# A change to a kernel

A Trainium2 kernel in raw Bass. Each change is traced through the code before it is run; then its result is given, and at the end why.

## The inputs

From the reference program:

~~~python
D_MODEL = 1024
BATCH = 1
SEQ = 1024
DEPTH = 1
M_HEADS = 4
M_V_DIM = 128
M_QK_DIM = 64
M_CHUNK = 64
A_HEADS = 8
A_HEAD_DIM = 64
WINDOWS = (128, 512, 2048)
DILATIONS = (1, 4, 16)
ROT_DIM = A_HEAD_DIM // 4
ROPE_THETA = 500000.0
MIX_WIDTH = M_HEADS * M_V_DIM + A_HEADS * A_HEAD_DIM
IN_SPLITS = (M_HEADS * M_QK_DIM, M_HEADS * M_QK_DIM, M_HEADS * M_V_DIM, M_HEADS * M_V_DIM,
             4 * M_HEADS, A_HEADS * A_HEAD_DIM, A_HEADS * A_HEAD_DIM, A_HEADS * A_HEAD_DIM)
IN_COLS = sum(IN_SPLITS)
D_FF = 2816
N_MOD = 9
HALF_STEP = 0.5
EPS = 1e-6
NEG_INF = -1e30
DEPTH_2 = 2
HEAD_DIM = 64
ATTN_W = D_MODEL // 2
N_Q_HEADS = ATTN_W // HEAD_DIM
N_KV_HEADS = N_Q_HEADS // 4
GQA_GROUP = N_Q_HEADS // N_KV_HEADS
KV_W = N_KV_HEADS * HEAD_DIM
CONV_W = D_MODEL // 4
CONV_HEADS = CONV_W // HEAD_DIM
CONV_K = 3
FFT_W = D_MODEL // 4
FFT_GROUP_DIM = 64
FFT_GROUPS = FFT_W // FFT_GROUP_DIM
MIX_W = ATTN_W + CONV_W + FFT_W
IN_W = sum(IN_SIZES)
GRID_W = 64
def setup_inputs(seed=0):
    out = dict(first_inputs(seed))
    for name, value in second_inputs(seed + 1).items():
        if name != "x":
            out[name + "_2"] = value
    return out
def setup_inputs(seed=0):
    import zlib
    import numpy as np
    out = dict(_drawn_inputs(seed))
    spreads = {}
    factors = {'g_ffn1': 8.0,
     'g_mix': 7.952,
     'g_q': 8.0,
     'g_k': 8.0,
     'g_mh': 51.436,
     'g_ffn2': 8.0,
     'g_final': 2.763,
     'b_ada_2': 8.0,
     'q_gain_2': 8.0,
     'k_gain_2': 8.0,
     'ln_b_2': 3.898}
    for name, (base, spread) in spreads.items():
        noise = np.random.default_rng([zlib.crc32(name.encode()), seed]).standard_normal(out[name].shape)
        drawn = base * np.exp(spread * noise) if base else spread * noise
        out[name] = __import__('jax').numpy.asarray(drawn.astype(out[name].dtype))
    for name, factor in factors.items():
        out[name] = (out[name] * factor).astype(out[name].dtype)
    return out
~~~

## The kernel

This version passes the check below. Parts that the changes do not touch are left out, as marked.

~~~python
from contextlib import ExitStack
import numpy as np
import concourse.bass as bass
from concourse import mybir
F32 = mybir.dt.float32
F32R = mybir.dt.float32r
ALU = mybir.AluOpType
ACT = mybir.ActivationFunctionType
AX = mybir.AxisListType
P = 128
S = 1024
D = 1024
KT = D // P
ST = S // P
HALF = 512
# ... lines 16 to 19 left out
FF_GROUPS = (2,) * 9 + (4,)
FF_START = tuple(2 * g for g in range(10)) + (22,)
# ... lines 22 to 24 left out
NS = 2
RAW = 2
EARLY = 8
BLK = 2048
M_HEADS, M_QK, M_V = 4, 64, 128
# ... lines 30 to 56 left out
        self.sem, self.owner, self.step, self.latest = sem, owner, step, latest
        self.value, self.count, self.dry = {}, 0, True
    def mark(self, *event):
        self.count += self.step
        self.value[event] = self.count
        self.latest[self.owner] = (self.sem, self.count)
        return self.sem, self.step
    def at(self, *event):
        if self.dry:
            return self.sem, self.value.get(event, 1)
        return self.sem, self.value[event]
    def now(self):
        return self.sem, self.count
class Idle:
    def then_inc(self, sem, n):
        return self
    def wait_ge(self, sem, n):
        return self
# ... lines 75 to 82 left out
        self.full = psum[:, 2 * i:2 * i + 2, :].rearrange("p a b -> p (a b)")
        self.half = [psum[:, 2 * i + h, :] for h in range(2)]
class Pairs:
    def __init__(self, psum):
        self.pairs = [Pair(psum, i) for i in range(4)]
        self.of, self.place = {}, {}
        self.begin()
    def begin(self):
        self.turn, self.kept, self.until = 0, set(), [None] * 8
    def wait_for(self, e, banks):
        waits = []
        for b in banks:
            if self.until[b] is not None and self.until[b] not in waits:
                waits.append(self.until[b])
        for before, which in waits:
            e.wait_ge(*before.at(*which))
    def take(self, e, key, emptied, *event):
        self.turn += self.turn % 2
        while self.turn // 2 % 4 in self.kept:
            self.turn += 2
        i = self.turn // 2 % 4
# ... lines 104 to 109 stand in the diff
        return self.pairs[i]
    def take_bank(self, e, key, emptied, *event):
        while self.turn // 2 % 4 in self.kept:
            self.turn += 1
        b = self.turn % 8
        self.turn += 1
        self.wait_for(e, (b,))
        self.until[b] = (emptied, event)
        self.of[key] = self.pairs[b // 2].half[b % 2]
# ... lines 119 to 124 left out
        self.until[b] = (emptied, event)
        self.of[key] = self.pairs[b // 2].half[b % 2]
# ... lines 127 to 134 left out
class Blocks:
    def __init__(self, plan, entry, chunk_end):
        self.plan, self.entry, self.chunk_end = plan, entry, chunk_end
        self.index = {tag: n for n, (_, _, _, tag) in enumerate(plan)}
        self.at, self.due = 0, []
    def finish(self):
        while self.due:
            self.chunk_end(*self.due.pop(0))
    def step(self):
        kind, _, _, tag = self.plan[self.at]
        if kind == "ada" and tag[2] == 0:
            self.finish()
        for part in range(parts_of(tag)):
            self.entry(self.at, part)
        if kind == "ada" and tag[2] == KT // 2 - 1:
            self.due.append(tag[:2])
        self.at += 1
        return kind
    def prepare_x(self):
        while self.plan[self.at][0] == "ada":
            self.step()
        self.entry(self.at, 0)
    def prepare_y(self):
        if parts_of(self.plan[self.at][3]) == 2:
            self.entry(self.at, 1)
        self.at += 1
    def prepare(self):
        while self.at < len(self.plan) and self.step() == "ada":
            pass
    def get(self, tag):
        self.finish()
        n = self.index[tag]
        while self.at <= n:
            self.step()
        if all(kind == "ada" for kind, _, _, _ in self.plan[n + 1:self.at]):
            self.prepare()
        return n
    def drain_ada(self):
        while self.at < len(self.plan) and self.plan[self.at][0] == "ada":
            self.step()
            self.finish()
def step(pending):
    for g in list(pending):
        try:
            next(g)
        except StopIteration:
            pending.remove(g)
def steps(generator, n=99):
    for _ in range(n):
# ... lines 184 to 191 left out
    for _ in prepare(0):
# ... lines 193 to 229 left out
def make_plan(ins):
    plan = []
    ada = [(0, i, kp) for i in range(N_ADA1) for kp in range(4)] + \
          [(l, i, kp) for l in (1, 2) for i in range(N_ADA2) for kp in range(4)]
    def plan_ada(n):
        for _ in range(min(n, len(ada))):
            l, i, kp = ada.pop(0)
# ... lines 237 to 266 left out
        for i, (heads, half) in enumerate(OUT2_BLOCKS):
            plan.append(("w", columns(ins["w_out_2"][l][4 * heads:4 * heads + 4], half, HALF), (4, HALF), ("out2", l, i)))
    return plan
def memory(nc, ctx):
    t = Box()
    def sb(name, shape, dt, scope):
        return scope.enter_context(nc.sbuf_tensor(name, shape, dt))
# ... lines 274 to 277 left out
    t.psum = ctx.enter_context(nc.psum_tensor("psum", [P, 8, HALF], F32))
    t.x = sb("x", [P, KT, S], F32, ctx)
    t.vec = sb("vec", [P, NVEC], F32, ctx)
    t.mats = sb("mats", [P, 2 * P], F32, ctx)
    t.mod1 = sb("mod1", [P, N_ADA1 * KT], F32, ctx)
    t.mod2 = sb("mod2", [P, 2 * N_ADA2 * KT], F32, ctx)
    t.cs = sb("cs", [P, KT], F32, ctx)
    t.cols = sb("cols", [P, 80], F32, ctx)
    t.ln = sb("norm_cols", [P, ST, 2, 9], F32, ctx)
    t.acc = sb("ada_acc", [P, D], F32, ctx)
    t.one = sb("one", [P, 1], F32, ctx)
    t.eps = sb("eps", [P, 3], F32, ctx)
    t.sq = sb("sq", [P, S], F32, ctx)
    t.sqh = [t.sq[:, h * HALF:(h + 1) * HALF] for h in range(2)]
# ... lines 292 to 296 left out
    def gap(name, size, scope):
        sb(f"{name}_gap", [P, size // 4], F32, scope)
# ... lines 299 to 303 left out
    for n in (1, 2):
        f = t.ffn[n] = Box()
        with ExitStack() as sc:
            back = halves(f"h{n}b", sc)
            with ExitStack() as over:
                m = f.norm = Box()
# ... lines 310 to 316 stand in the diff
            with ExitStack() as over:
                f.copies = [sb(f"copy{n}_{i}", [P, 2 * S], F32, over) for i in range(A_SLOTS)]
            f.ah, f.al = [], []
            for i in range(A_SLOTS):
                f.ah.append(sb(f"a{n}_hi{i}", [P, S], F32R, sc))
                f.al.append(sb(f"a{n}_lo{i}", [P, S], F32R, sc))
# ... lines 323 to 334 left out
        m.mats = sb(f"{name}_mats", [P, 2 * P], F32, scope)
# ... lines 336 to 366 left out
        m.qk = [sb(f"ml_{n}", [P, S], F32, sc) for n in ("q0", "q1")] + [None, None]
        m.C = sb("ml_C", [P, 2, ST, M_V + 1], F32, sc)
        m.nb = rings("ml_minus_M", 2, [P, ST, P], F32, sc)
        m.qw = [sb("ml_qw0", [P, S], F32, sc)]
        m.qk[3] = sb("ml_k1", [P, S], F32, sc)
# ... lines 372 to 377 left out
        m.qk[2] = sb("ml_k0", [P, S], F32, sc)
        m.colsB = sb("ml_colsB", [P, ST, P], F32, sc)
        gap("ml_2", 512, sc)
        m.hs = rings("ml_hs", 2, [P, ST, M_V], F32, sc)
        m.dn = rings("ml_den", 2, [P, 12], F32, sc)
        m.ss = sb("ml_ss", [P, 3, ST], F32, sc)
# ... lines 384 to 388 left out
        m.mats = sb("ml_mats", [P, 3 * P], F32, sc)
# ... lines 390 to 428 left out
        m.acc = sb(f"{name}_acc", [P, S], F32, scope)
# ... lines 430 to 491 left out
def scratch(nc):
# ... lines 493 to 501 left out
    d.mix = nc.dram_tensor("mix_scratch", [KT, P, S], F32).ap()
# ... lines 503 to 507 left out
def program_of(nc, ctx, ins, out):
    t, d = memory(nc, ctx), scratch(nc)
    ps = Pairs(t.psum)
    plan = make_plan(ins)
    latest, point, signals = {}, {}, []
    def signal(name, owner, step=1):
        signals.append(Signal(ctx.enter_context(nc.semaphore(name)), owner, step, latest))
        return signals[-1]
    def loaded(name, owner, n):
        return [signal(f"{name}{i}", owner, 16) for i in range(n)]
    def here(me, name):
# ... lines 519 to 525 stand in the diff
    x_turned, z_turned = signal("x_turned", "PE"), signal("z_turned", "PE")
    ml_masked, w_sums, ml_scaled = (signal(n, "Pool") for n in ("ml_masked", "w_sums", "ml_scaled"))
    cs_done, w_hi, squared, guessed = (signal(n, "ACT") for n in ("cs_done", "w_hi", "squared", "guessed"))
    h_hi, gate_silu, a_hi, rope_act = (signal(n, "ACT") for n in ("h_hi", "gate_silu", "a_hi", "rope_act"))
    out_hi, staged, exped, num_hi = (signal(n, "ACT") for n in ("out_hi", "staged", "exped", "num_hi"))
    half_res, mix_hi, copied = (signal(n, "ACT") for n in ("half_res", "mix_hi", "copied"))
    ml_act, conv_act, four_act = (signal(n, "ACT") for n in ("ml_act", "conv_act", "four_act"))
    ln_squares, ln_z, ln_h, ln_hi, x_tok = (signal(n, "ACT") for n in ("ln_squares", "ln_z", "ln_h", "ln_hi", "x_tok"))
    ready, w_done, mod = (signal(n, "DVE") for n in ("ready", "w_done", "mod"))
    norm, scaled, h_lo, gated, a_lo = (signal(n, "DVE") for n in ("norm", "scaled", "h_lo", "gated", "a_lo"))
# ... lines 536 to 538 left out
    mix_lo, ml_dve, conv_dve, four_dve = (signal(n, "DVE") for n in ("mix_lo", "ml_dve", "conv_dve", "four_dve"))
# ... lines 540 to 546 left out
    ml_qk, ml_v = loaded("ml_qk_in", "SP", 4), loaded("ml_v_in", "SP", 2)
    w_stored, ml_w_in = signal("ml_inter_stored", "SP", 16), loaded("ml_inter_in", "SP", 4)
# ... lines 549 to 554 left out
    st_stored = loaded("st_stored", "POOL", 4)
# ... lines 556 to 560 left out
    mean1024, ident = t.mats[:, 0:P], t.mats[:, P:2 * P]
    cols, sqh = t.cols, t.sqh
    def vc(name, i=0, n=1):
        return t.vec[:, VEC[name][0] + i:VEC[name][0] + i + n]
# ... lines 565 to 577 left out
    def raw_of(n):
        size = int(np.prod(plan[n][2]))
        return (t.early[n] if n < EARLY else t.raw[n % RAW])[:, 0:size]
    def landed(n):
        return (early_in[n] if n < EARLY else w_in[n % RAW]).at(n)
    place, part_before, turn, small, first, order_ = {}, {}, 0, 0, 0, []
    for n, (kind, _, shape, tag) in enumerate(plan):
        for part in range(parts_of(tag) if kind == "w" else 0):
# ... lines 586 to 588 left out
            if parts_of(tag) == 1:
                if tag[0] == "gu" and tag[2] == 0:
                    first = turn
                elif tag[0] == "down" and tag[3] == 0:
                    turn = first
                at_, size = turn * BLK, int(np.prod(shape))
                turn = 1 - turn
# ... lines 596 to 600 left out
            over = [key for key, a, b in order_ if a < at_ + size and at_ < b]
# ... lines 602 to 604 left out
    t.mix1.at.mask = t.raw[first_out1 % RAW][:, 0:1920]
# ... lines 606 to 612 left out
    def gated_weights(n):
        tag = plan[n][3]
        return tag[0] == "out2" and OUT2_BLOCKS[tag[2]][1] == 1
    def part_split(n, part):
        tag = plan[n][3]
# ... lines 618 to 623 stand in the diff
        return plan[n][3] in (("out1", 1), ("out2", 0, 0), ("out2", 0, 1), ("out2", 1, 0), ("out2", 1, 1))
    def block_at(tag):
        return next(b for b, entry in enumerate(plan) if entry[3] == tag)
# ... lines 627 to 649 left out
    def scale_col(l, k):
        return cols[:, (24, 64)[l] + k:(24, 64)[l] + k + 1]
    def shift_col(l, k):
        return t.mod2[:, l * N_ADA2 * KT + k:l * N_ADA2 * KT + k + 1]
    def mod_cols(layer, i):
# ... lines 655 to 661 stand in the diff
            for j in range(KT):
                mm = e.transpose(p.full[:, j * P:(j + 1) * P], t.acc[:, j * P:(j + 1) * P], ident)
            mm.then_inc(*ada_turned.mark(layer, i))
# ... lines 665 to 668 left out
        def tile(bank, m, h, n, whi, wlo, hi, lo, width=256, order=None, ready_at=None, ends=(True, True)):
# ... lines 670 to 774 left out
        def gemm_rows(p, key, half, whi, wlo, h, ready_at=None, between=None, block_end=None):
# ... lines 776 to 893 left out
        def proj1():
# ... lines 895 to 917 left out
            for b in PROJ_ORDER[6:]:
                n_, whi, wlo = block(("in1", b))
                for mm_ in range(2 if b < 12 else 1):
# ... lines 921 to 928 left out
                    if b == 11 and mm_ == 0:
                        while rows:
                            step(rows)
                        ml_early()
                if b == 6:
                    while pending:
                        step(pending)
# ... lines 936 to 941 stand in the diff
            e.wait_ge(*ml_qk[2 + pr].at(2 + pr))
            for c in range(ST):
                mm = e.transpose(p.full[:, c * P:(c + 1) * P], m.qk[2 + pr][:, c * P:(c + 1) * P], ident)
            mm.then_inc(*ml_pe.mark("k", pr))
        def ml_early():
            ml_keys(0)
            p = ps.take(e, ("ml dec",), ml_dve, "dec")
            e.wait_ge(*ml_const.at("tabs"))
            e.wait_ge(*ml_dve.at("decays"))
# ... lines 951 to 956 stand in the diff
            part = slice(lo, lo + 64)
            qt, kt = m.qk[pr], m.qk[2 + pr]
            if h == 2:
                ml_keys(1)
            if h % 2 == 0:
                yield
            for dr in range(2):
# ... lines 964 to 970 stand in the diff
                    e.wait_ge(*ml_dve.at("ones"))
                    for j in range(j0, min(j0 + 4, ST - 1)):
                        c = j if dr == 0 else ST - 1 - j
                        mm = e.matmul(p.full[part, (j % 4) * 256:(j % 4) * 256 + M_V + 1], m.kw[dr][:, c, :],
                                      m.v1[c // 4][:, c % 4, h, :], start=True, stop=True)
                    mm.then_inc(*ml_pe.mark("kv", h, j0, dr))
                    yield
            p = ps.take(e, ("ml s", h), ml_dve, "S", h, 1)
            e.wait_ge(*ml_qk[pr].at(pr))
# ... lines 980 to 984 left out
        def ml_outputs(h):
            m = t.ml
            i, pr, lo = h % 2, h // 2, 64 * (h % 2)
# ... lines 988 to 997 stand in the diff
                        local = e.matmul(to, m.E[i][dr][:, c, :], m.v1[c // 4][:, c % 4, h, :], start=True, stop=False)
                        inter = e.matmul(to, m.qw[dr][part, c * P:(c + 1) * P], m.C[part, dr, j, :], start=False, stop=True)
                    local.then_inc(*ml_pe.mark("l", h, dr, c0))
                    inter.then_inc(*ml_pe.mark("i", h, dr, c0))
# ... lines 1002 to 1015 left out
        def attention(name, mix, kv_of, a, masked, early=()):
# ... lines 1017 to 1020 left out
            def scores(u):
                hd, i = u // ST, u % ST
                kv = kv_of(hd)
# ... lines 1024 to 1043 left out
            def times_v(w, part):
                hd, i = (2 * w) // ST, (2 * w) % ST
                kv, z = kv_of(hd), w // 2
# ... lines 1047 to 1058 left out
            for u in range(n + 4):
# ... lines 1060 to 1065 left out
                if u == 4:
                    emptied = (name, "o"), res_done, name, n // 4 - 1
# ... lines 1068 to 1081 left out
        def out_proj(m, name, at_name, tag, first_own, order, stage):
# ... lines 1083 to 1090 left out
            for dd in range(4):
                _, whi, wlo = places[dd // 2]
# ... lines 1093 to 1255 left out
    def scalar_program(e):
        blocks = Blocks(plan, lambda n, part: round_weights(n, part), lambda layer, i: None)
# ... lines 1258 to 1285 left out
        def guess_half(stat, m, h):
            e.wait_ge(*sum_done.at(stat, h))
            guess(stat, h, ps.of[("stat", stat)].half[h], t.eps[:, 0:1], m.r[h])
        def shifted(stage, m, h_, ish, h):
            for k in range(KT):
                e.wait_ge(*scaled.at(stage, k, h))
                e.activation(h_[0][h][:, k, :], tile_of(m, k, h)[0], ACT.Identity,
                             bias=t.mod1[:, ish * 8 + k:ish * 8 + k + 1]).then_inc(*h_hi.mark(stage, k, h))
                yield
        def square_half(stage, dd, h, acc, place):
# ... lines 1296 to 1298 left out
            else:
                j = place.next()
                if j >= 2:
                    e.wait_ge(*summed_g.at(stage, "place", j - 2))
                dst = sqh[j % 2]
            e.activation(dst, t.x[:, dd, h * HALF:(h + 1) * HALF], ACT.Square).then_inc(*squared.mark(stage, dd, h))
        def squares(stage, dd, acc):
            for h in range(2):
# ... lines 1307 to 1310 left out
                e.activation(acc[:, c] if dd == 0 else sqh[h], t.x[:, dd, c], ACT.Square).then_inc(*squared.mark(stage, dd, h))
        def ffn(n):
            f, stage = t.ffn[n], f"ffn{n}"
            ish, stat = (0, "ffn1") if n == 1 else (6, "after mix")
            if n == 1:
                e.wait_ge(*ready.at("eps"))
                for k in range(KT):
                    for h in range(2):
                        e.wait_ge(*x_in[k // 4].at())
                        if k >= 1:
                            e.wait_ge(*sum_done.at("x", k - 1, h))
# ... lines 1322 to 1333 stand in the diff
                bias = (0.0, t.mod1[:, ish * 8 + NS:ish * 8 + 2 * NS], cols[:, 48:48 + NS], 0.0)[j]
                if j == 3:
                    e.wait_ge(*tile_done.at("up", n, 1))
                for k in range(NS):
                    e.wait_ge(*t_sums.at(n, j, k))
                    e.activation(f.T[j][0][:, k, :], sum_tile(f.norm, j, k), ACT.Identity,
                                 bias=bias[:, k:k + 1] if j in (1, 2) else 0.0).then_inc(*h_hi.mark(stage, "T", j, k))
# ... lines 1341 to 1396 left out
            place, m = Counter(), t.proj1
# ... lines 1398 to 1413 left out
        def rope(m, ring, mt, key, before):
# ... lines 1415 to 1422 left out
            e.activation(mt[1], ps.of[("rope sum", key)].full, ACT.Abs_reciprocal_sqrt,
                         bias=t.eps[:, 0:1]).then_inc(*rope_act.mark("guess", key))
# ... lines 1425 to 1452 left out
        def proj1():
# ... lines 1454 to 1472 left out
            for b in PROJ_ORDER[6:]:
                blocks.get(("in1", b))
                for m_ in range(2 if b < 12 else 1):
# ... lines 1476 to 1481 left out
                    e.activation(out, ps.of[key].full, ACT.Sigmoid if b in (10, 11) else ACT.Identity,
                                 scale=M_QK ** -0.5 if b == 9 else 1.0,
                                 bias=vc("gate_bias") if b == 12 else 0.0).then_inc(*staged.mark(key))
# ... lines 1485 to 1501 left out
        def ml_keys(pr):
            e.wait_ge(*ml_pe.at("k", pr))
            e.activation(t.ml.ktok[:, :, pr * P:(pr + 1) * P], ps.of[("ml k", pr)].full.rearrange("p (c k) -> p c k", c=ST),
                         ACT.Identity).then_inc(*ml_act.mark("k", pr))
        def ml_decay(h, dr):
# ... lines 1507 to 1510 left out
            for c in range(ST):
                e.activation(E[:, c, :], (m.nb[dr] if h else E)[:, c, :], ACT.Exp,
                             bias=m.colsA[:, c, row:row + 1]).then_inc(*ml_act.mark("E", h, dr))
        def ml_weighted(h):
            m = t.ml
            for dr in range(2):
                row = 32 * dr + h
                e.wait_ge(*(ml_pe.at("kv", h - 1, 4, dr) if h else ml_act.now()))
                for c in range(ST):
                    e.activation(m.kw[dr][:, c, :], m.ktok[:, c, h * 64:(h + 1) * 64], ACT.Identity,
                                 scale=m.colsB[:, c, 64 + row:64 + row + 1]).then_inc(*ml_act.mark("kw", h, dr))
        def ml_prepare(h):
            if h % 2 == 0:
                if h:
                    ml_keys(h // 2)
                    e.wait_ge(*ml_act.now())
# ... lines 1527 to 1529 left out
            for dr in range(2):
                if h:
                    ml_decay(h, dr)
                yield
            for _ in range(5):
                yield
        def ml_outputs(h):
            m, n = t.ml, 0
            for dr in range(2):
                for c0 in (0, 4):
                    sums = ps.of[("ml l", h, dr, c0)].full.rearrange("p (c v) -> p c v", c=4)[:, :, M_V:M_V + 1]
                    e.wait_ge(*ml_pe.at("i", h, dr, c0))
                    if dr:
                        e.wait_ge(*ml_dve.at("h", h, 0, c0))
                    elif h:
                        e.wait_ge(*ml_dve.at("h", h - 1, 1, c0))
                    e.activation(m.dn[n % 2][:, 0:4].unsqueeze(2), sums, ACT.Abs).then_inc(*ml_act.mark("abs", h, dr, c0))
                    n += 1
                    yield
        def ml_norm(h):
            m, i = t.ml, h % 2
            if h == 0:
                e.wait_ge(*st_stored[1].at("p1b", 11))
            for f in range(2):
                e.wait_ge(*ml_dve.at("h", h, 1, 4))
                if h:
                    e.wait_ge(*ml_dve.at("ss", h - 1, f))
                e.activation(sqh[f].rearrange("p (c v) -> p c v", c=4), m.hs[i][:, 4 * f:4 * f + 4, :],
                             ACT.Square).then_inc(*ml_act.mark("square", h, f))
            e.wait_ge(*ml_dve.at("mean", h))
            e.activation(m.ss[:, 1, :], m.ss[:, 0, :], ACT.Abs_reciprocal_sqrt,
                         bias=t.eps[:, 0:1]).then_inc(*ml_act.mark("guess", h))
            yield
            yield
            yield
# ... lines 1565 to 1624 left out
        def first_value(l, j, which, bias):
            e.activation(ln_col(j, which, GUESS), ln_col(j, which, SQ), ACT.Abs_reciprocal_sqrt, scale=1.0 / D,
                         bias=bias).then_inc(*ln_squares.mark(l, j, which))
# ... lines 1628 to 1652 left out
        def tokens_1():
            o = t.b2[0].o
            for what, j in TOKENS_1_ACT:
                if what == "s":
                    e.wait_ge(*ln_x.at("o", j))
                    sum_of_squares(0, j, 0, ps.of[("tokens", j)].full, 0.0)
                    e.activation(ln_col(j, 1, ROOT), ln_col(j, 0, SQ), ACT.Identity, scale=LN_EPS / D,
                                 bias=t.eps[:, 2:3]).then_inc(*ln_squares.mark("small", j))
                    if j == ST - 1:
                        e.activation(t.ln[:, :, 0, GUESS:GUESS + 1], t.ln[:, :, 0, SQ:SQ + 1], ACT.Abs_reciprocal_sqrt, scale=1.0 / D,
                                     bias=t.eps[:, 0:1]).then_inc(*ln_squares.mark("roots"))
# ... lines 1664 to 1778 left out
        for _ in ml_norm(M_HEADS - 1):
# ... lines 1780 to 1787 left out
        place, f = Counter(), t.ffn[2]
        front = shifted("ffn2", f.norm, f.h, 6, 0)
        for h in range(2):
            for dd in range(4, KT):
                if place.n < 2:
                    e.wait_ge(*summed.at("mix", 3, place.n))
# ... lines 1794 to 1804 left out
    def vector_program(e):
        blocks = Blocks(plan, lambda n, part: take_block(n, part), lambda layer, i: end_chunk(layer, i))
        chunk_before = [None]
        def take_block(n, part):
            kind, _, _, tag = plan[n]
            if low_by_pool(n):
                return
            if kind == "w":
# ... lines 1813 to 1816 left out
                                    ALU.subtract).then_inc(*w_done.mark(n, part, "plain"))
                    hi, lo, src = hi[:, BLK // 2:BLK], lo[:, BLK // 2:BLK], t.sq[:]
                e.wait_ge(*w_hi.at(n, part))
# ... lines 1820 to 1825 stand in the diff
                k = 2 * kp + j
# ... lines 1827 to 1836 stand in the diff
                    e.scalar_tensor_tensor(out=t.acc[:], in0=w_, scalar=cv, in1=t.acc[:], op0=ALU.mult,
                                           op1=ALU.add).then_inc(*w_done.mark(*event))
            w_done.value[(n,)] = w_done.count
        def end_chunk(layer, i):
            chunk_before[0] = (layer, i)
            dst = mod_cols(layer, i)
            e.wait_ge(*ada_turned.at(layer, i))
            e.tensor_reduce(dst, ps.of[("ada", layer, i)].full.rearrange("p (j k) -> p j k", j=KT), AX.X,
# ... lines 1845 to 1851 stand in the diff
            e.wait_ge(*passed("ACT", name))
        def newton(stage, h, var, epsc, m, kind="var"):
            e.wait_ge(*guessed.at(stage, h))
            e.scalar_tensor_tensor(out=m.u, in0=m.r[h], scalar=-0.5, in1=m.r[h], op0=ALU.mult,
                                   op1=ALU.mult).then_inc(*norm.mark("half square", stage, h))
            e.wait_ge(*norm.now())
            e.scalar_tensor_tensor(out=m.u, in0=var, scalar=epsc, in1=m.u, op0=ALU.add,
                                   op1=ALU.mult).then_inc(*norm.mark(kind, stage, h))
            e.wait_ge(*norm.now())
            e.scalar_tensor_tensor(out=m.r[h], in0=m.u, scalar=1.5, in1=m.r[h], op0=ALU.add,
                                   op1=ALU.mult).then_inc(*norm.mark("r", stage, h))
        def low_part(stage, k, h, src, sh, h_):
            e.wait_ge(*h_hi.at(stage, k, h))
# ... lines 1865 to 1871 stand in the diff
                e.scalar_tensor_tensor(out=cols[:, 0:8], in0=mod_cols(0, isc), scalar=1.0, in1=vc(gain, 0, 8),
                                       op0=ALU.add, op1=ALU.mult).then_inc(*norm.mark("scale", stage))
            ready = norm.now()
# ... lines 1875 to 1887 left out
        def sum_squares(stage, dd, acc):
            if dd:
                for h in range(2):
# ... lines 1891 to 1894 left out
                    e.tensor_tensor(acc[:, c], acc[:, c], sqh[h], ALU.add).then_inc(*summed.mark(stage, dd, h))
        def ffn(n):
            f, stage = t.ffn[n], f"ffn{n}"
# ... lines 1898 to 1907 stand in the diff
            fence(f"{stage} h")
            shifts = mod_cols(0, igt - 2)
            e.tensor_tensor(cols[:, 48:48 + NS], shifts[:, NS:2 * NS], shifts[:, 0:NS], ALU.subtract).then_inc(
                *norm.mark("shifts", stage))
            def token_sums(j):
                for k in range(NS):
                    e.wait_ge(*h_hi.at(stage, "T", j, k))
                    src, (hi, lo) = sum_tile(f.norm, j, k), (v[:, k, :] for v in f.T[j])
                    if j in (1, 2):
                        if j == 2 and k == 0:
                            e.wait_ge(*norm.at("shifts", stage))
                        bias = shifts[:, NS + k:NS + k + 1] if j == 1 else cols[:, 48 + k:49 + k]
# ... lines 1920 to 2140 left out
        def ml_early():
# ... lines 2142 to 2147 left out
            for g in range(2):
                e.memset(m.v1[g][:, :, :, M_V:M_V + 1], 1.0).then_inc(*ml_dve.mark("ones"))
        def ml_prepare(h):
# ... lines 2151 to 2157 left out
            for j0 in (0, 4):
                for dr in range(2):
                    p = ps.of[("ml kv", h, j0, dr)]
                    e.wait_ge(*ml_pe.at("kv", h, j0, dr))
                    if h >= 2 and j0 == 0:
                        e.wait_ge(*ml_pe.at("i", h - 2, 1, 4))
                    for j in range(j0, min(j0 + 4, ST - 1)):
                        e.wait_ge(*(ml_dve.now() if j != j0 else
                                    ml_dve.at("C", h, 0, dr) if j0 else ml_dve.at("zero C")))
                        e.scalar_tensor_tensor(out=m.C[part, dr, j + 1, :], in0=m.C[part, dr, j, :],
                                               scalar=m.decB[part, pr, dr, j:j + 1],
                                               in1=p.full[part, (j % 4) * 256:(j % 4) * 256 + M_V + 1],
                                               op0=ALU.mult, op1=ALU.add).then_inc(*ml_dve.mark("C", h, j0, dr))
                    yield
            e.wait_ge(*ml_pe.at("s", h))
            for dr in range(2):
# ... lines 2174 to 2179 stand in the diff
            i = h % 2
            for dr in range(2):
                row = 32 * dr + h
                for c0 in (0, 4):
                    p3 = ps.of[("ml l", h, dr, c0)].full.rearrange("p (c v) -> p c v", c=4)
                    de = m.dn[n % 2]
                    yield
                    e.wait_ge(*ml_act.at("abs", h, dr, c0))
                    e.tensor_tensor(de[:, 4:8].unsqueeze(2), de[:, 0:4].unsqueeze(2), m.colsB[:, c0:c0 + 4, row:row + 1],
                                    ALU.max).then_inc(*ml_dve.mark("den", h, dr, c0))
                    e.wait_ge(*ml_dve.now())
                    e.reciprocal(de[:, 8:12], de[:, 4:8]).then_inc(*ml_dve.mark("1/den", h, dr, c0))
                    dst = m.hs[i][:, c0:c0 + 4, :]
                    e.wait_ge(*ml_dve.now())
                    if dr == 0:
                        if h == 0 and c0 == 0:
                            e.wait_ge(*st_stored[0].at("p1b", 12))
                        if h >= 2:
                            e.wait_ge(*ml_pe.at("o", h - 2))
                        e.tensor_tensor(dst, p3[:, :, 0:M_V], de[:, 8:12].unsqueeze(2).to_broadcast([P, 4, M_V]),
                                        ALU.mult).then_inc(*ml_dve.mark("h", h, dr, c0))
# ... lines 2201 to 2240 left out
        def attention(name, mix, m, tag, masked, early=None):
# ... lines 2242 to 2280 left out
            def scale_last(z):
# ... lines 2282 to 2284 left out
                event = (name, z, "sums") if gated_ else (name, z)
# ... lines 2286 to 2608 left out
    def gpsimd_program(e):
# ... lines 2610 to 2625 left out
        def add_squares(stage, items, acc):
            place = Counter()
# ... lines 2628 to 2641 left out
        def proj1():
# ... lines 2643 to 2658 left out
            for kind, b, half in P1B_ORDER:
# ... lines 2660 to 2678 left out
                if b in (6, 7):
                    e.wait_ge(*staged.at(("in1", 2 * b + half)))
                    e.dma_start(d.mv[:, 4 * half:4 * half + 4, (b % 2) * 256:(b % 2 + 1) * 256],
                                out[:].rearrange("p (a b) -> p a b", a=4)).then_inc(*done.mark("p1b", j))
                else:
                    e.wait_ge(*staged.at(("in1", 2 * b + half)))
                    e.dma_start(d.proj[8 + 2 * (b - 8) + half], out[:]).then_inc(*done.mark("p1b", j))
                j += 1
            fence("mlstm")
            for i in range(j - 2, j):
                e.wait_ge(*st_stored[i % 2].at("p1b", i))
        def causal(h):
            m = t.ml
            for dr in range(2):
                if h == 0 and dr == 0:
# ... lines 2694 to 2700 stand in the diff
            m, part = t.ml, slice(64 * (h % 2), 64 * (h % 2) + 64)
            e.wait_ge(*ml_qk[h // 2].at(h // 2))
            e.wait_ge(*ml_masked.now())
            for dr in range(2):
                e.wait_ge(*ml_w_in[2 * (h % 2) + dr].at(h))
                e.tensor_tensor(m.qw[dr][part, :], m.qw[dr][part, :], m.qk[h // 2][part, :], ALU.mult).then_inc(
                    *ml_scaled.mark(h, dr))
        def mlstm():
# ... lines 2709 to 2715 stand in the diff
                if h + 2 < M_HEADS:
                    causal(h + 2)
                    weigh_queries(h + 2)
                else:
                    e.wait_ge(*ml_pe.at("kv", M_HEADS - 1, 4, 1))
# ... lines 2721 to 2723 left out
                e.dma_start(d.mix[h], m.st[h % 2][:]).then_inc(*st_stored[h % 2].mark("ml", h))
# ... lines 2725 to 2730 left out
        def load_kv(name, a, kv):
            i, r, tile = kv % 2, slice(64 * (kv % 2), 64 * (kv % 2) + 64), 4 + kv // 2
            for k_, src in ((a.kh, d.qk_hi), (a.kl, d.qk_lo)):
                for o in (0, 64):
                    e.dma_start(k_[i][o:o + 64, :], src[tile][r, :]).then_inc(*k_in[i].mark(name, kv))
            e.dma_start(a.v[i][:], d.v[kv // 4].rearrange("p (a h) d -> p a h d", h=4)[:, :, kv % 4, :]).then_inc(
# ... lines 2737 to 2864 left out
        def ffn(n):
            last = None
            for i in range(2, FF_TILES):
# ... lines 2868 to 2872 left out
                if last is not None:
                    e.wait_ge(*w_done.at(last, 0))
                elif n == 2:
                    e.wait_ge(*summed_g.now())
                else:
                    e.wait_ge(*sum_done.at("x", KT - 1, 1))
# ... lines 2879 to 2884 left out
                last = b
# ... lines 2886 to 2894 left out
        e.wait_ge(*ada_turned.at(2, N_ADA2 - 1))
        row(t.acc, ins["rows"][0], "final")
        block2(0)
        block2(1)
    def sync_program(e):
# ... lines 2900 to 2906 stand in the diff
                    dst = dst.rearrange("p (a b) -> p a b", a=shape[0])
                if n >= EARLY + RAW:
                    e.wait_ge(*split_done(n - RAW))
                e.dma_start(dst, src).then_inc(sem, inc)
                issued[0] += 1
        def first_block(tag):
            return next(n for n, entry in enumerate(plan) if entry[3] == tag)
        def p1b_stored(kind, b, half=0):
            tiles_ = [entry for entry in P1B_ORDER if entry[0] in ("tile", "cols")]
            j = tiles_.index((kind, b, half))
            e.wait_ge(*st_stored[j % 2].at("p1b", j))
        def mlstm():
# ... lines 2919 to 2922 left out
            def inter_rows(h):
                part = slice(64 * (h % 2), 64 * (h % 2) + 64)
                for dr in range(2):
                    if h >= 2:
                        e.wait_ge(*ml_pe.at("i", h - 2, dr, 4))
                    e.dma_start(m.qw[dr][part, :], d.ml_w[32 * dr + h].unsqueeze(0).to_broadcast([64, S])).then_inc(
# ... lines 2929 to 3093 left out
    count = (j <= 64).astype(int) + ((j % 4 == 0) & (j <= 256)) + (j % 16 == 0)
# ... lines 3095 to 3161 left out
def program(nc, arrays):
    ins = {}
    for n, v in arrays.items():
        ins[n[3:]] = nc.dram_tensor(n, list(v.shape), mybir.dt.from_np(v.dtype), kind="ExternalInput").ap()
# ... lines 3166 to 3176 left out
~~~

## The check

Each version is built for the chip and then run in the instruction-level simulator with its race detector on. The run must end, and the outputs must be finite and agree with the reference within bounds. A version can fail by a data race, a semaphore race, a deadlock, NaN or inf, wrong values, a read of memory that it has not written, or a refusal by the build. The simulator fills memory that was never written with NaN and refuses most reads of bytes that still belong to an earlier tile.

## Change 1, to the kernel above

~~~diff
--- before.py
+++ after.py
@@ -104,6 +104,11 @@
         self.turn += 2
         self.wait_for(e, (2 * i, 2 * i + 1))
         return self.over(i, key, emptied, *event)
+    def due(self):
+        turn = self.turn + self.turn % 2
+        while turn // 2 % 4 in self.kept:
+            turn += 2
+        return self.until[2 * (turn // 2 % 4)]
     def over(self, i, key, emptied, *event):
         self.until[2 * i] = self.until[2 * i + 1] = (emptied, event)
         self.of[key], self.place[key] = self.pairs[i], i
@@ -310,7 +315,9 @@
                 m.kept = [None, None]
                 m.kept[0] = rings(f"nf{n}_k0", 2 * NS, [P, HALF], F32, over)
                 m.t = rings(f"nf{n}_t", 3, [P, HALF], F32, over)
-                m.u = sb(f"nf{n}_u", [P, HALF], F32, over)[:]
+                m.u = sb(f"nf{n}_u", [P, HALF], F32, over)[:] if n == 2 else t.acc[:, 0:HALF]
+                if n == 1:
+                    gap("nf1_u", 2 * 1024, over)
                 m.kept[1] = rings(f"nf{n}_k1", 2 * NS, [P, HALF], F32, over)
                 gap(f"nf{n}", 56 * 1024 - (4 * NS + 4) * 2 * 1024, over)
                 m.r = [sb(f"nf{n}_r{h}", [P, HALF], F32, over)[:] for h in range(2)]
@@ -519,7 +526,8 @@
         point[(me, name)] = latest.get(me, (signals[0].sem, 1))
     def passed(who, name):
         return point.get((who, name), (signals[0].sem, 1))
-    tile_done, ada_turned, sum_done = (signal(n, "PE") for n in ("tile_done", "ada_turned", "sum_done"))
+    tile_done, ada_turned, sum_done, products_done = (signal(n, "PE") for n in (
+        "tile_done", "ada_turned", "sum_done", "products_done"))
     rope_sum, rope_turn, v_turned = (signal(n, "PE") for n in ("rope_sum", "rope_turn", "v_turned"))
     scored, num_turned, pv_done = (signal(n, "PE") for n in ("scored", "num_turned", "pv_done"))
     ml_pe, four_pe, sums_row = signal("ml_pe", "PE"), signal("four_pe", "PE"), signal("sums_row", "PE")
@@ -618,6 +626,8 @@
         if gated_weights(n):
             return tuple(v[:] for v in t.b2[tag[1]].w[tag[2] - 2])
         return t.hi[:, place[n, part]], t.lo[:, place[n, part]]
+    def multiplied(n):
+        return plan[n][0] == "ada" and plan[n][3] in ((0, 1, 0), (0, 1, 1))
     def halves_of(n):
         return part_split(n, 0)
     def low_by_pool(n):
@@ -655,7 +665,23 @@
         a = i * KT if layer == 0 else ((layer - 1) * N_ADA2 + i) * KT
         return (t.mod1 if layer == 0 else t.mod2)[:, a:a + KT]
     def tensor_program(e):
-        blocks = Blocks(plan, lambda n, part: None, lambda layer, i: turn_chunk(layer, i))
+        blocks = Blocks(plan, lambda n, part: chunk_products(n), lambda layer, i: turn_chunk(layer, i))
+        def chunk_products(n):
+            if not multiplied(n):
+                return
+            kp = plan[n][3][2]
+            if kp == 0:
+                ps.take(e, ("products",), mod, "products")
+                e.wait_ge(*cs_done.at())
+            p = ps.of[("products",)]
+            e.wait_ge(*landed(n))
+            for k in (2 * kp, 2 * kp + 1):
+                w = raw_of(n)[:, (k % 2) * D:(k % 2 + 1) * D]
+                for j in range(KT):
+                    mm = e.matmul(p.full[:, j * KT // 2 + k:j * KT // 2 + k + 1], w[:, j * P:(j + 1) * P], t.cs[:, k:k + 1],
+                                  start=True, stop=True)
+            if kp == 1:
+                mm.then_inc(*products_done.mark())
         def turn_chunk(layer, i):
             p = ps.take(e, ("ada", layer, i), mod, "sum", layer, i)
             e.wait_ge(*w_done.at("chunk", layer, i))
@@ -936,6 +962,17 @@
                     here("PE", "proj1b")
                     rows.append(rows_turn(m))
             here("PE", "mlstm")
+        def keep_busy(place, *events):
+            counts = [ml_dve.at(*event)[1] for event in events]
+            emptied = ps.due()
+            if emptied is not None and emptied[0] is ml_dve:
+                counts.append(ml_dve.at(*emptied[1])[1])
+            sem, count = ml_dve.sem, max(counts)
+            for step_ in (9, 6, 3):
+                if count > step_:
+                    e.wait_ge(sem, count - step_)
+                for _ in range(2):
+                    e.matmul(place.full[:, M_V + 4:2 * P - 4], ident, t.mats[:, 0:P - 8], start=True, stop=True)
         def ml_keys(pr):
             m = t.ml
             p = ps.take(e, ("ml k", pr), ml_act, "k", pr)
@@ -951,6 +988,7 @@
             mm = e.matmul(p.full[:, 0:ROWS * ST], t.ml.mats[0:ROWS, 0:P], t.proj1.dex[:].rearrange("p a b -> p (a b)"),
                           start=True, stop=True)
             mm.then_inc(*ml_pe.mark("dec"))
+        last = [None]
         def ml_prepare(h):
             m = t.ml
             i, pr, lo = h % 2, h // 2, 64 * (h % 2)
@@ -964,7 +1002,7 @@
                 yield
             for j0 in (0, 4):
                 for dr in range(2):
-                    p = ps.take(e, ("ml kv", h, j0, dr), ml_dve, "C", h, j0, dr)
+                    p = last[0] = ps.take(e, ("ml kv", h, j0, dr), ml_dve, "C", h, j0, dr)
                     e.wait_ge(*ml_act.at("kw", h, dr))
                     for g in range(2):
                         e.wait_ge(*ml_v[g].at(g))
@@ -988,10 +1026,11 @@
             part = slice(lo, lo + 64)
             for dr in range(2):
                 for c0 in (0, 4):
-                    p = ps.take(e, ("ml l", h, dr, c0), ml_dve, "h", h, dr, c0)
+                    keep_busy(last[0], ("S", h, dr), ("C", h, 4, dr))
+                    p = last[0] = ps.take(e, ("ml l", h, dr, c0), ml_dve, "h", h, dr, c0)
                     e.wait_ge(*ml_dve.at("S", h, dr))
                     e.wait_ge(*ml_dve.at("C", h, 4, dr))
-                    e.wait_ge(*ml_scaled.at(h, dr))
+                    e.wait_ge(*(ml_scaled.at(h, dr) if h else ml_dve.at("weighed", dr)))
                     for c in range(c0, c0 + 4):
                         j = c if dr == 0 else ST - 1 - c
                         to = p.full[:, (c % 4) * 256:(c % 4) * 256 + M_V + 1]
@@ -1322,12 +1361,13 @@
                         e.activation(sqh[h], t.x[:, k, h * HALF:(h + 1) * HALF], ACT.Square).then_inc(*squared.mark("x", k, h))
                 while blocks.at < EARLY:
                     blocks.step()
-                    blocks.finish()
+                for h in range(2):
+                    guess_half(stat, f.norm, h)
                 blocks.prepare()
-                guess_half(stat, f.norm, 0)
                 steps(shifted(stage, f.norm, f.h, ish, 0))
             blocks.get(("gu", n, 0))
-            guess_half(stat, f.norm, 1)
+            if n == 2:
+                guess_half(stat, f.norm, 1)
             steps(shifted(stage, f.norm, f.h, ish, 1))
             fence(f"{stage} h")
             def token_sums(j):
@@ -1820,6 +1860,8 @@
                 e.tensor_tensor(like(src, lo), src, like(src, hi.bitcast(F32)), ALU.subtract).then_inc(*w_done.mark(n, part))
                 w_done.value[(n,)] = w_done.count
                 return
+            if multiplied(n):
+                return
             layer, i, kp = tag
             e.wait_ge(*landed(n))
             for j in range(2):
@@ -1827,10 +1869,12 @@
                 w_ = raw_of(n)[:, j * D:(j + 1) * D]
                 cv = t.cs[:, k:k + 1] if layer == 0 else vc("c_2", k)
                 event = ("chunk", layer, i) if k == KT - 1 else ("chunk", layer, i, k)
-                if k == 0:
+                if k == (KT // 2 if (layer, i) == (0, 1) else 0):
                     e.wait_ge(*cs_done.at())
                     if chunk_before[0] is not None:
                         e.wait_ge(*ada_turned.at(*chunk_before[0]))
+                    if (layer, i) == (0, 1):
+                        e.wait_ge(*norm.at("r", "ffn1", 1))
                     e.tensor_scalar(t.acc[:], w_, cv, None, ALU.mult).then_inc(*w_done.mark(*event))
                 else:
                     e.wait_ge(*w_done.now() if k % 2 else w_done.at("chunk", layer, i, k - 1))
@@ -1845,7 +1889,15 @@
                             ALU.add).then_inc(*mod.mark("sum", layer, i))
             bias = vc("b_ada", i * KT, KT) if layer == 0 else vc("b_ada_2", ((layer - 1) * N_ADA2 + i) * KT, KT)
             e.wait_ge(*mod.now())
+            if (layer, i) == (0, 1):
+                bias = cols[:, 56:64]
             e.tensor_tensor(dst, dst, bias, ALU.add).then_inc(*mod.mark(layer, i))
+        def add_products():
+            e.wait_ge(*products_done.at())
+            e.tensor_reduce(cols[:, 56:64], ps.of[("products",)].full[:, 0:KT * KT // 2].rearrange("p (j k) -> p j k", j=KT),
+                            AX.X, ALU.add).then_inc(*mod.mark("products"))
+            e.wait_ge(*mod.now())
+            e.tensor_tensor(cols[:, 56:64], cols[:, 56:64], vc("b_ada", KT, KT), ALU.add).then_inc(*mod.mark("biased"))
         def fence(name):
             here("DVE", name)
             e.wait_ge(*passed("PE", name))
@@ -1865,7 +1917,8 @@
             e.scalar_tensor_tensor(out=h_[1][h][:, k, :], in0=src, scalar=sh, in1=h_[0][h][:, k, :].bitcast(F32), op0=ALU.add,
                                    op1=ALU.subtract).then_inc(*h_lo.mark(stage, k, h))
         def modulated(stage, stat, m, h_, gain, ish, isc, h):
-            newton(stat, h, ps.of[("stat", stat)].half[h], t.eps[:, 0:1], m)
+            if stage != "ffn1":
+                newton(stat, h, ps.of[("stat", stat)].half[h], t.eps[:, 0:1], m)
             if h == 0:
                 e.wait_ge(*mod.at(0, isc))
                 e.wait_ge(*mod.at(0, ish))
@@ -1898,10 +1951,18 @@
             igt = 2 if n == 1 else 8
             stat = "ffn1" if n == 1 else "after mix"
             if n == 1:
+                while blocks.at < EARLY // 2:
+                    blocks.step()
+                blocks.finish()
+                for h in range(2):
+                    if h:
+                        e.wait_ge(*norm.at("r", stat, 0))
+                    newton(stat, h, ps.of[("stat", stat)].half[h], t.eps[:, 0:1], f.norm)
                 while blocks.at < EARLY:
                     blocks.step()
-                    blocks.finish()
+                add_products()
                 blocks.prepare()
+                blocks.finish()
                 steps(modulated(stage, stat, f.norm, f.h, f"g_ffn{n}", igt - 2, igt - 1, 0))
             blocks.get(("gu", n, 0))
             steps(modulated(stage, stat, f.norm, f.h, f"g_ffn{n}", igt - 2, igt - 1, 1))
@@ -2174,6 +2235,11 @@
                 e.wait_ge(*ml_act.at("E", h, dr))
                 e.tensor_tensor(m.E[i][dr][:], m.E[i][dr][:], ps.of[("ml s", h)].full.rearrange("p (c t) -> p c t", c=ST),
                                 ALU.mult).then_inc(*ml_dve.mark("S", h, dr))
+                if h == 0:
+                    e.wait_ge(*ml_qk[0].at(0))
+                    e.wait_ge(*ml_w_in[dr].at(0))
+                    e.tensor_tensor(m.qw[dr][part, :], m.qw[dr][part, :], m.qk[0][part, :], ALU.mult).then_inc(
+                        *ml_dve.mark("weighed", dr))
             yield
         def ml_outputs(h):
             m, n = t.ml, 0
@@ -2694,7 +2760,7 @@
                     e.wait_ge(*ml_const.at("tabs"))
                 E, table = (m.nb if h else m.E[0])[dr], m.mats[:, (1 + dr) * P:(2 + dr) * P]
                 e.wait_ge(*minus_M_in[2 + dr if h else dr].at(h))
-                if h:
+                if h >= 2:
                     e.wait_ge(*ml_scaled.now())
                 e.tensor_tensor(E[:], E[:], table.unsqueeze(1).to_broadcast([P, ST, P]), ALU.add).then_inc(*ml_masked.mark(h, dr))
         def weigh_queries(h):
@@ -2709,7 +2775,6 @@
             m = t.ml
             for h in range(2):
                 e.dma_start(m.mo[h][:], d.proj[12 + h]).then_inc(*mo_in[h].mark(h))
-            weigh_queries(0)
             causal(1)
             weigh_queries(1)
             for h in range(M_HEADS - 1):
@@ -2900,7 +2965,7 @@
         issued = [0]
         def weights(upto):
             while issued[0] < min(upto, len(plan)):
-                n = issued[0]
+                n = {EARLY - 2: EARLY, EARLY - 1: EARLY - 2, EARLY: EARLY - 1}.get(issued[0], issued[0])
                 _, src, shape, _ = plan[n]
                 dst, (sem, inc) = raw_of(n), (early_in[n] if n < EARLY else w_in[n % RAW]).mark(n)
                 if len(shape) == 2:
~~~

### Trace

1. Hunks in order.
 - `due()` looks up the pair that the next `take` will use.
 - `m.u` of ffn1 moves to `t.acc[:, 0:HALF]`, with a gap of 2048 bytes left in its place.
 - New PE semaphore `products_done`; `multiplied(n)` names ada blocks (0,1,0) and (0,1,1).
 - `chunk_products` on PE puts 32 columns into a PSUM pair.
 - `keep_busy` adds filler matmuls into `last[0]`, called in `ml_outputs`; the wait on `ml_scaled` for h=0 becomes one on `("weighed", dr)`.
 - ACT guesses both halves earlier.
 - DVE skips the multiplied blocks, starts chunk (0,1) at k=4, adds `add_products`, and runs `newton` between the chunks.
 - The h=0 query weighting moves from Pool to DVE; `causal(1)` loses a wait.
 - SP issues block 8 before blocks 6 and 7.

2. `m.u` in `t.acc`: can Newton overwrite chunk (0,0)? DVE steps blocks 0 to 3, and `blocks.finish()` runs `end_chunk(0, 0)`, which holds `e.wait_ge(*ada_turned.at(layer, i))`. The transposes have then read `t.acc`. The second Newton waits `norm.at("r", stat, 0)`, so the first has read `m.u`. Chunk (0,1) overwrites `t.acc` at k=4 after `norm.at("r", "ffn1", 1)`. That is closed by those three waits. The gap is 512 fp32, or 2048 bytes, equal to the buffer removed, so addresses after it do not move.

3. `chunk_products`: are the operands legal and the sum complete? `w[:, j*P:(j+1)*P]` is [128,128] as stationary and `t.cs[:, k:k+1]` is [128,1] as moving, so the output is [128,1] at column 4j+k. With j=0..7 and k=0..3 the columns are 0 to 31, all in the first bank of the pair. Each column is written once with `start=True`, so clearing the bank's bits loses no sum. `add_products` reads 32 columns as (8,4) and reduces over k. DVE accumulates k=4..7 in `t.acc`; PE turns it, and `end_chunk` adds `cols[:, 56:64]`, which holds the other half and the bias. Both halves are counted once.

4. Order of `cols[:, 56:64]`: the reduce is followed by `mod.now()`, then the bias add. In `end_chunk(0, 1)` another `e.wait_ge(*mod.now())` stands before the read and covers "biased". `add_products` comes before `blocks.prepare()`, and `blocks.finish()` precedes `modulated`, so `mod.at(0, isc)` is met by instructions already issued. The printed uses of `cols` (0..7, 24.., 48..49, 64..) miss 56 to 63; other uses are in lines left out.

5. Does the new order deadlock? DVE's chunk (0,1) now needs Newton, which needs ACT's guess, which needs PE's statistic. PE's ffn order is left out; nothing printed places `turn_chunk(0, 1)` before the statistic. ACT's guess follows its own squares, and ACT's `chunk_end` is empty, so dropping `finish` there removes no instruction.

6. SP order: issued indices 6, 7, 8 map to blocks 8, 6, 7, each once. Block 8 is below `EARLY + RAW` = 10, so it waits for nothing in either version. `split_done(n - RAW)` starts at block 8, so the missing `w_done.value` of blocks 4 and 5 is not asked for there.

7. Query weighting on DVE for h=0. `part` is 0:64 for both inputs and the output, so the quadrants agree. The loads are covered by `ml_qk[0].at(0)` and `ml_w_in[dr].at(0)`, index 2*(0%2)+dr. PE reads `m.qw` after `ml_dve.at("weighed", dr)`. The row DMA for h=2 waits `ml_pe.at("i", 0, dr, 4)`, after the use. The dropped wait in `causal(1)` guarded no bytes that `causal(1)` writes, since it writes `m.nb`. Nothing is left open in this place.

8. `keep_busy` waits: the targets are `count - 9`, `- 6`, `- 3`, where `count` is the largest of S, C and the due pair's event. `take` and the next two waits ask for those same full counts, so no new deadlock arises. `ml_dve` is incremented by DVE alone. The fillers are fp32 [128,128] by [128,120] into columns 132 to 251, also 120 wide, inside one bank.

9. Who else uses that bank? Real slots hold columns 0 to 128 and 256 to 384 of each bank, so the bytes are disjoint. Take h=1, dr=0. The trip for c0=0 sets `p = last[0] = ps.take(...)` and writes the pair. The last matmuls increment `ml_pe` for "l" and "i". ACT then passes `e.wait_ge(*ml_pe.at("i", h, dr, c0))` and reads `sums`, whose first two columns are in the pair's first bank; DVE later reads `p3[:, :, 0:M_V]` from it.
 On the trip for c0=4, unless another generator has taken a kv pair in between, `last[0]` is still that pair. PE's first act is `keep_busy(last[0], ("S", h, 0), ("C", h, 4, 0))`. S and C of (h, 0) were already awaited at c0=0. The due pair is a different one, and its event is an older read.

10. Does any wait hold the fillers until the abs and "h" reads of `place` are done? No: the required event would be `("h", h, dr, c0)` of that pair, which is not in `events`, and the due pair is not `place`. Even the wait nearest the target stops 3 increments short. So six matmuls write the first bank of `place` on all 128 partitions while ACT and DVE read the same bank, unordered in both directions. If `last[0]` is instead a kv pair, the readers are the `scalar_tensor_tensor` chain on C, and for (h+1) no listed event covers them either.

11. Is this a fault when the bytes are disjoint? The Trainium skill's PSUM page says a TensorE write and a VectorE or ScalarE read of one bank and quadrant raise a collision even at disjoint columns, and that the readers then mostly get wrong data; the guard has to be by bank. The 4-column margins answer only byte overlap. The check counts a PSUM bank conflict among data races.

12. Could `place` have been retaken? Between the last kv take and the first `keep_busy` the printed takes are "ml s", perhaps "ml k" and an output turn, fewer than four. No overwrite of live columns is shown.

13. Weighing: the ffn1 rearrangement and the moved weighting close on printed waits. The fillers leave PE writes unordered with ACT and DVE reads of one bank, on nearly every trip of `ml_outputs`. A detector that judges by bytes alone would let them pass, and the values would then stay right, so a pass remains possible. The forecast is a data race by bank conflict in the mLSTM outputs.

Verdict before the run: it fails with a data race (chance of passing: 46 in 100).

### Result

The version failed with a data race.

~~~text
PsumBankConflict: PSUM bank conflict (core 0): DVE READ(psum) and the earlier PE WRITE(psum) both use PSUM bank 6, partitions 0-31, and nothing orders them: the earlier instruction is PE instruction #4837 and engine DVE is only synchronized with PE instructions through #4825.
Prior Instruction I-5371 :  PE Matmult out=[dt.float32@psum_set+3204:[[4096, 128], [1, 120]]] in=[dt.float32@mats_set:[[256, 128], [1, 120]], dt.float32@mats_set+128:[[256, 128], [1, 128]]] start_tensor_calc=True stop_tensor_calc=True tile_size=(128, 128) tile_position=(0, 0) 
Current Instruction I-23548 : DVE TensorScalarPtr wait:S[ml_dve]>=53 out=[dt.float32@ml_C_set+1677:[[2064, 64], [1, 129]]] in=[dt.float32@ml_C_set+1548:[[2064, 64], [1, 129]], dt.float32@ml_decay_set+12:[[32, 64], [1, 1]], dt.float32@psum_set+3072:[[4096, 64], [1, 129]]] op0=AluOpType.mult reverse0=False op1=AluOpType.add reverse1=False apply_transpose=False is_tensor_scalar_addr=False is_scalar_tensor_tensor=True is_tensor_tensor_scan=False negate_second_output=False  update:S[ml_dve]++1
~~~

## Trying a fix

Step 10, kv-pair case: PE's filler at `psum_set+3204` is column 132 of bank 6. DVE reads column 0 (`+3072`) for `("C", 0, 4, 1)`, synchronized through #4825, not #4837. Fillers need an emptied bank: the pair just taken, for whose readers `take` has waited, supplies it on every trip.

~~~diff
--- before.py
+++ after.py
@@ -105,9 +105,4 @@
         self.wait_for(e, (2 * i, 2 * i + 1))
         return self.over(i, key, emptied, *event)
-    def due(self):
-        turn = self.turn + self.turn % 2
-        while turn // 2 % 4 in self.kept:
-            turn += 2
-        return self.until[2 * (turn // 2 % 4)]
     def over(self, i, key, emptied, *event):
         self.until[2 * i] = self.until[2 * i + 1] = (emptied, event)
@@ -965,7 +960,4 @@
         def keep_busy(place, *events):
             counts = [ml_dve.at(*event)[1] for event in events]
-            emptied = ps.due()
-            if emptied is not None and emptied[0] is ml_dve:
-                counts.append(ml_dve.at(*emptied[1])[1])
             sem, count = ml_dve.sem, max(counts)
             for step_ in (9, 6, 3):
@@ -989,5 +981,4 @@
                           start=True, stop=True)
             mm.then_inc(*ml_pe.mark("dec"))
-        last = [None]
         def ml_prepare(h):
             m = t.ml
@@ -1003,5 +994,5 @@
             for j0 in (0, 4):
                 for dr in range(2):
-                    p = last[0] = ps.take(e, ("ml kv", h, j0, dr), ml_dve, "C", h, j0, dr)
+                    p = ps.take(e, ("ml kv", h, j0, dr), ml_dve, "C", h, j0, dr)
                     e.wait_ge(*ml_act.at("kw", h, dr))
                     for g in range(2):
@@ -1027,6 +1018,6 @@
             for dr in range(2):
                 for c0 in (0, 4):
-                    keep_busy(last[0], ("S", h, dr), ("C", h, 4, dr))
-                    p = last[0] = ps.take(e, ("ml l", h, dr, c0), ml_dve, "h", h, dr, c0)
+                    p = ps.take(e, ("ml l", h, dr, c0), ml_dve, "h", h, dr, c0)
+                    keep_busy(p, ("S", h, dr), ("C", h, 4, dr))
                     e.wait_ge(*ml_dve.at("S", h, dr))
                     e.wait_ge(*ml_dve.at("C", h, 4, dr))
~~~

Each filler now follows the wait for its pair's old readers and precedes the matmuls that signal its new ones, so both sides are ordered. Its accumulation bits are cleared before `local` starts. The waits on S and C stop short of full waits that follow anyway, so no new deadlock arises and no memory is added. The remaining risk is a fault of the moved weighting or the ffn1 rearrangement that the early stop hid. Chance of passing: 85 in 100.

The patched version passed the check.

The pass bears out the cause, and the patch cures the fault: fillers now write only a pair whose old readers `take` has waited for. It adds no wait, but gives up `due` and all filler work during the wait for that pair; on a trip with `c0` 4, S and C were already awaited. The try says that the accumulation bits are cleared before `local` starts; a filler sets them on its own columns, and it is the `start=True` of `local` that clears the bank's bits, so no sum is harmed. No other printed place needs mending. The moved weighting and the ffn1 rearrangement were not tested alone, nor was the patched version run on a chip.

## Why change 1 failed

The deciding rule is in the Trainium skill's PSUM page and the message: bank by quadrant, not address. Before the change, each printed mLSTM matmul into a pair came after `take` had waited for that pair's last readers. A chip would be harmed when the two accesses overlap in time: the page says that disjoint columns still collide and that the reader mostly gets wrong data.

The trace in hindsight. The forecast of the trace was right. Steps 9 to 11 decided it: `place` is still being read, the waits stop 3 increments short, and the rule is by bank. Step 11 miscounts one margin: the lower is 3 columns (129 to 131), not 4. The trace worked the "ml l" pair at head 1, while the message names the kv pair of head 0; step 10 only touched that chain, and there spoke of head h+1. For the reported read S(0, 0) would have been enough had it been awaited in full, since DVE issues it after that C chain. By the printed increments the reported read's own count is 3 below that of S(0, 0): the waits that stop 9 and 6 short leave it open, and the one that stops 3 short still leaves open the next read of that bank, the one for `j` 5. For an "ml l" pair even full waits on S and C would not have done. That conflict is likely too but was not run on its own; the patched version has neither.

Step 5 rested on PE order left out, step 4 on unseen `cols` uses and step 12 on a guessed take order. The patched version leaves the ffn1 rearrangement, the query weighting on DVE and the load order as the change made them, so its pass settles the doubts of steps 2 to 7 for the simulator.

To carry over. When filler matmuls are added to a PSUM pair that is in use, check that every read of the same bank and quadrant is ordered against them, directly or through another engine's wait: an earlier reader for instance by a wait for its full count, not a count some increments short of it, and a later reader for instance by a wait for the fillers or for a matmul issued after them; disjoint columns do not separate TensorE writes from VectorE or ScalarE reads.
